# A change to a kernel

A Trainium2 kernel in raw Bass. Each change is traced through the code before it is run; then its result is given, and at the end why.

## The inputs

From the reference program:

~~~python
D_MODEL = 1024
BATCH = 1
SEQ = 512
DEPTH = 1
DEC_BATCH = 8
DEC_SEQ = 1
PAST_LEN = 4096
PAGE_SIZE = 128
D_MIX = D_MODEL
D_POOL = D_MIX // 4
D_CONV = D_MIX // 4
D_LRU = D_MIX // 2
D_IN = D_POOL + 2 * D_CONV + 2 * D_LRU
SPLITS = (D_POOL, D_POOL + D_CONV, D_POOL + 2 * D_CONV, D_POOL + 2 * D_CONV + D_LRU)
POOL_WINDOWS = (2, 4, 8, 16)
N_POOL_GROUPS = len(POOL_WINDOWS)
POOL_GROUP = D_POOL // N_POOL_GROUPS
POOL_BUF = max(POOL_WINDOWS) - 1
CONV_WIDTH = 31
CONV_BUF = CONV_WIDTH - 1
LRU_CONV_WIDTH = 4
LRU_BUF = LRU_CONV_WIDTH - 1
LRU_HEADS = 8
LRU_HEAD_DIM = D_LRU // LRU_HEADS
LRU_C = 8.0
N_EXPERTS = 32
TOP_K = 4
D_FF = D_MODEL
SWIGLU_ALPHA = 1.702
SWIGLU_LIMIT = 7.0
MOE_BLOCK = 128
RMS_EPS = 1e-6
LN_EPS = 1e-5
kernel_name = "hybrid_pool_conformer_rglru_moe_decoder_step"
~~~

The reference program's inputs, by name, type and shape:

~~~text
x_prompt: float32 [1, 512, 1024]
x_sample: float32 [8, 1, 1024]
state_pool: float32 [1, 8, 15, 256]
state_conv: float32 [1, 8, 30, 256]
state_lru_conv: float32 [1, 8, 3, 512]
state_lru_h: float32 [1, 8, 512]
c_prompt: float32 [1, 1024]
c_sample: float32 [8, 1024]
ada_w: float32 [1, 1024, 6144]
ada_b: float32 [1, 6144]
norm1_g: float32 [1, 1024]
w_in: float32 [1, 1024, 1792]
pool_w: float32 [1, 4, 64, 64]
pool_scale: float32 [1, 256]
conv_dw: float32 [1, 31, 256]
conv_b: float32 [1, 256]
conv_ln_g: float32 [1, 256]
conv_ln_b: float32 [1, 256]
lru_conv_w: float32 [1, 4, 512]
lru_conv_b: float32 [1, 512]
lru_wa: float32 [1, 8, 64, 64]
lru_ba: float32 [1, 512]
lru_wx: float32 [1, 8, 64, 64]
lru_bx: float32 [1, 512]
lru_lambda: float32 [1, 512]
w_out: float32 [1, 1024, 1024]
norm2_g: float32 [1, 1024]
router_w: float32 [1, 1024, 32]
router_b: float32 [1, 32]
moe_w_gate: float32 [1, 32, 1024, 1024]
moe_b_gate: float32 [1, 32, 1024]
moe_w_up: float32 [1, 32, 1024, 1024]
moe_b_up: float32 [1, 32, 1024]
moe_w_down: float32 [1, 32, 1024, 1024]
moe_b_down: float32 [1, 32, 1024]
final_g: float32 [1024]
~~~

## The kernel

This version passes the check below. Parts that the changes do not touch are left out, as marked.

~~~python
from contextlib import ExitStack
import concourse.bass as bass
from concourse import mybir
F32 = mybir.dt.float32
F32R = mybir.dt.float32r
I32 = mybir.dt.int32
U32 = mybir.dt.uint32
ALU = mybir.AluOpType
ACT = mybir.ActivationFunctionType
AX = mybir.AxisListType
P = 128
D = 1024
KC = D // P
SEQ, NB = 512, 8
TOK = SEQ + NB
TT = SEQ // P + 1
ROWS = [P] * (TT - 1) + [NB]
NC = NB + 1
# ... lines 19 to 22 left out
E, K, DFF = 32, 4, 1024
K_PE = 2
XTRA = 24
# ... lines 26 to 63 left out
TURNS, GATHERS = plan_turns()
# ... lines 65 to 68 left out
ALL_BLOCKS, ALL_TURNS = blocks_before(E), turns_before(E)
# ... lines 70 to 77 left out
def trunk_program(nc, x_prompt, x_sample, state_pool, state_conv, state_lru_conv, state_lru_h, c_prompt, c_sample,
# ... lines 79 to 84 left out
    def place(start, *items):
        out, at = [], base + start
        for name, shape, dt in items:
            out.append(nc.alloc_sbuf_tensor_at(name, shape, dt, offset=at))
            n = 4
            for s in shape[1:]:
                n *= s
            at += -(-n // 32) * 32
        assert at <= top, (name, at, top)
        return out, at - base
    (w_lo, w_hi), _ = place(0, ("w_lo", [P, R_LO, CH], F32R), ("w_hi", [P, R_HI, CH], F32R))
    (raw,), X0 = place(0, ("raw", [P, 12, CH], F32))
    (stack,), SEND = place(STACK_SLOTS[0] * CH * 4, ("stack", [P, 2, 4, XW], F32))
    assert SEND <= (STACK_SLOTS[-1] + 1) * CH * 4
    (ident, id4, tri, ones, iota1, pmod, prmT, etab, iota0, ecol, krow0, kcol0, bsel, cols, task_i, cT, tokv, wts, wfull,
     adab), XC = place(
        X0, ("ident", [P, P], F32), ("id4", [P, 32], F32), ("tri", [P, P], F32), ("ones", [P, P], F32), ("iota1", [P, P], F32),
        ("pmod", [P, P], F32), ("prmT", [P, 112], F32), ("etab", [P, E + XTRA], F32),
        ("iota0", [P, COLS], F32), ("ecol", [E, P], F32), ("krow0", [E, E], F32), ("kcol0", [E, 1], F32), ("bsel", [12, 12, NC], F32),
        ("cols", [P, 64], F32), ("task_i", [1, 64], I32), ("cT", [P, KC, NC], F32), ("tokv", [P, TT, K], F32),
        ("wts", [P, TT, K], F32), ("wfull", [P, TT, E], F32), ("adab", [P, 512], F32))
    A0 = XC
    (hT_hi, hT_lo), W0 = place(A0, ("hT_hi", [P, KC, TOK], F32R), ("hT_lo", [P, KC, TOK], F32R))
    (oT, oS, _), OEND = place(A0, ("oT", [P, TT - 1, 2, KC, P], F32R), ("oS", [P, KC, NB], F32), ("oS_pad", [P, KC, NB], F32))
    assert OEND <= W0
    (scr1,), _ = place(A0, ("scr1", [P, D], F32))
    (W,), Z0 = place(W0, ("W", [P, 10, TOK], F32))
    (x1,), _ = place(W0, ("x1", [P, TT, D], F32))
    PW = PB + SEQ
    (tail,), _ = place(W0, ("tail", [38, 3 * 512], F32))
    (modA, cv, cvs, lr, ng, c_all, st_pool, st_conv, st_lru, st_h, hf, mT, hs), Z1 = place(
        Z0, ("modA", [NC, 2048], F32), ("cv", [35, D_CONV], F32), ("cvs", [P, D_CONV], F32), ("lr", [8, D_LRU], F32), ("ng", [1, D], F32),
        ("c_all", [NC, D], F32), ("st_pool", [NB * PB, D_POOL], F32),
        ("st_conv", [NB * PB, 2, D_CONV], F32), ("st_lru", [NB * LB, D_LRU], F32), ("st_h", [NB, D_LRU], F32),
        ("hf", [P, 2, TOK], F32), ("mT", [P, 2 * KC, NC], F32), ("hs", [P, KC, NB], F32))
    (u_pool, a_conv, v_conv, sg_conv, x_lru, g_lru), B0 = place(
        Z0, ("u_pool", [P, 2, PB + TOK], F32), ("a_conv", [P, 2, CB + TOK], F32), ("v_conv", [P, 2, TOK], F32),
        ("sg_conv", [P, 2, TOK], F32), ("x_lru", [P, 4, LB + TOK], F32), ("g_lru", [P, 4, TOK], F32))
    (wdiag,), DEND = place(B0 - 8320, ("wdiag", [P, 2, 4, 8, 32], F32))
    assert DEND <= B0
    (bd_pool, bd_a, bd_x, modst, ng2, sT_conv, sT_pool, sT_lru, sT_h, h_tail, rc16,
     head, win_s), B1 = place(
        B0, ("bd_pool", [P, 2, P], F32), ("bd_a", [P, 4, P], F32), ("bd_x", [P, 4, P], F32), ("modst", [P, 2, P], F32), ("ng2", [P, 2, P], F32),
        ("sT_conv", [P, 2, NB * CB], F32), ("sT_pool", [P, 2, NB * PB], F32), ("sT_lru", [P, 4, NB * LB], F32),
        ("sT_h", [P, 4, NB], F32), ("h_tail", [P, 4, NB + 1], F32), ("rc16", [P, 2, 16], F32),
        ("head", [P, 16], F32), ("win_s", [P, 2, NB], F32))
    B2 = top - base - 4096 - 32
    B2 -= (base + B2) % 32
    (btab,), _ = place(B2, ("btab", [P, 2, 512], F32R))
    assert Z1 <= B0 and B1 <= B2, (Z1, B0, B1, B2)
    N0 = W0 + 6144
    (x2, g1b), XEND = place(X2_SLOTS[0] * CH * 4, ("x2", [P, TT, D], F32), ("g1b", [P, D], F32))
    (sh2b, A2b), YEND = place(X2_SLOTS[3] * CH * 4, ("sh2b", [P, D], F32), ("A2b", [P, D], F32))
    assert XEND <= (X2_SLOTS[2] + 1) * CH * 4 and YEND <= (X2_SLOTS[3] + 1) * CH * 4
    (g1s, sh2s, A2s, h2f, rw, h2T, rbb, bias_raw), R0 = place(
        N0, ("g1s", [NB, D], F32), ("sh2s", [NB, D], F32), ("A2s", [NB, D], F32), ("h2f", [P, 2, D], F32),
        ("rw", [P, KC, E], F32), ("h2T", [P, KC, P], F32), ("rbb", [P, E], F32), ("bias_raw", [P, 2, 512], F32))
    (logit, hot, hotr, mask, pp, rowm, tmpE4, v8, i8, i8f, smallE, choice, rows_i, task_n, task_f, slot1, slot_hot,
     task_hot, xsel, xsel2, idx_f, krow, kcol, over, under, onehot, rankc), R1 = place(
        A0, ("logit", [P, TT, E], F32), ("hot", [P, TT, K, E], F32), ("hotr", [P, TT, K, E], F32),
        ("mask", [P, TT, E], F32), ("pp", [P, TT, E], F32), ("rowm", [P, TT, E], F32), ("tmpE4", [P, K, E], F32),
        ("v8", [P, TT, 8], F32), ("i8", [P, TT, 8], U32), ("i8f", [P, TT, 8], F32), ("smallE", [P, 8, E], F32),
        ("choice", [P, TT, K], F32), ("rows_i", [P, TT, K], I32), ("task_n", [P, TT, K], I32),
        ("task_f", [P, TT, K], F32), ("slot1", [P, TT, K], F32), ("slot_hot", [P, TT * K, P], F32),
        ("task_hot", [P, TT * K, COLS], F32), ("xsel", [P, XTRA, E], F32), ("xsel2", [P, XTRA, E], F32),
        ("idx_f", [P, COLS], F32), ("krow", [E, E], F32), ("kcol", [E, 1], F32), ("over", [E, E], F32),
        ("under", [E, E], F32), ("onehot", [E, E], F32), ("rankc", [E, 1], F32))
    assert R0 <= B2 and R1 <= W0, (R0, R1, A0, B2, W0)
    (glu, act_t, aT, xa, xb, yst_a), M0 = place(
        A0, ("glu", [P, 3, 512], F32), ("act_t", [P, 3, 512], F32), ("aT", [P, 3, 4, P], F32), ("xa", [P, KC, P], F32),
        ("xb", [P, KC, P], F32), ("yst_a", [P, 3, 512], F32))
    (xc, yst_b), M1 = place(W0, ("xc", [P, KC, 32], F32), ("yst_b", [P, 2, 512], F32))
    (xrow, raw2, sel, gidx, sidx, sunit, qunit, gcur0, scur0, scur1), M2 = place(
        N0, ("xrow", [P, 2, D], F32), ("raw2", [P, NBUF - 12, CH], F32), ("sel", [P, P], F32R),
        ("gidx", [P, COLS], I32), ("sidx", [P, COLS], I32), ("sunit", [P, COLS, 2], I32), ("qunit", [P, 15, 2], I32), ("gcur0", [P, 1], I32),
        ("scur0", [P, 1], I32), ("scur1", [P, 1], I32))
    scur, xt = (scur0, scur1), (xa, xb, xc)
# ... lines 162 to 170 stand in the diff
    h2_d = nc.dram_tensor("h2_scratch", (TOK, D), F32).ap()
    y_d = nc.dram_tensor("y_scratch", (TOK * K * 2, 512), F32).ap()
    ctx = ExitStack()
    with ctx:
        psum = ctx.enter_context(nc.psum_tensor("psum", [P, 8, 512], F32))
        bk = [psum[:, i, :] for i in range(8)]
        def pair(i):
            return psum[:, i:i + 2, 0:TOK // 2]
        def two(ap):
            return ap.rearrange("p (h n) -> p h n", h=2)
        def sem(name):
            return ctx.enter_context(nc.semaphore(name))
        raw_full = [sem(f"raw_full{i}") for i in range(R_LO)]
        hi_done, lo_done, chunk_used = sem("hi_done"), sem("lo_done"), sem("chunk_used")
        m_full = [sem(f"m_full{i}") for i in range(NBUF)]
        m_used = sem("m_used")
        adab_loaded, bias_loaded = sem("adab_loaded"), sem("bias_loaded")
        c_loaded, x_loaded, prm_loaded, bd_zero = sem("c_loaded"), sem("x_loaded"), sem("prm_loaded"), sem("bd_zero")
        consts_done, pool_chain, dve_chain, act_chain = (
            sem("consts_done"), sem("pool_chain"), sem("dve_chain"), sem("act_chain"))
        cT_ps, cT_done, prm_ps, prm_done, st_ps = (
            sem("cT_ps"), sem("cT_done"), sem("prm_ps"), sem("prm_done"), sem("st_ps"))
        pads_done, silu_done = sem("pads_done"), sem("silu_done")
        ada_ev, modT_ps, modT_done = sem("ada_ev"), sem("modT_ps"), sem("modT_done")
        ss1_done, xn_done = sem("ss1_done"), sem("xn_done")
        xT_ps, h1_act, hT_done, xs_ps = sem("xT_ps"), sem("h1_act"), sem("hT_done"), sem("xs_ps")
        z_ps, z_ev = sem("z_ps"), sem("z_ev")
        xc_done, gates_ps, gates_done, lru_cols, lru_sqrt = (
            sem("xc_done"), sem("gates_ps"), sem("gates_done"), sem("lru_cols"), sem("lru_sqrt"))
        mix_done, sq_done, centered, ln_var, ln_sd, ln_pre, ln_sig = (
            sem("mix_done"), sem("sq_done"), sem("centered"), sem("ln_var"), sem("ln_sd"), sem("ln_pre"), sem("ln_sig"))
        pool_in, pool_ps, oT_done = sem("pool_in"), sem("pool_ps"), sem("oT_done")
        conv_done, tail_ps, pool_d_done, tail_out, old_rows = (
            sem("conv_done"), sem("tail_ps"), sem("pool_d_done"), sem("tail_out"), sem("old_rows"))
        mod_out, bc_loaded, rs_loaded = [sem("mod_out0"), sem("mod_out1")], sem("bc_loaded"), sem("rs_loaded")
        ada_sc, cvs_zero, stack_sp, stack_pl, conv_ps, conv_ev, wdiag_done = (
            sem("ada_sc"), sem("cvs_zero"), sem("stack_sp"), sem("stack_pl"), sem("conv_ps"), sem("conv_ev"), sem("wdiag_done"))
        x2_loaded, wo_ps, x2_done, x2_spill = sem("x2_loaded"), sem("wo_ps"), sem("x2_done"), sem("x2_spill")
        sd2_done, h2_ready, h2_spill, h2T_ps, h2T_done, logit_ps = (
            sem("sd2_done"), sem("h2_ready"), [sem("h2_spill0"), sem("h2_spill1")], sem("h2T_ps"), sem("h2T_done"), sem("logit_ps"))
        exp_in, exp_done, o_split, mu_ps, pp_done, slots_done, idx_ps, tables_done = (
            sem("exp_in"), sem("exp_done"), sem("o_split"), sem("mu_ps"), sem("pp_done"), sem("slots_done"),
            sem("idx_ps"), sem("tables_done"))
        tail_read = sem("tail_read")
        x_rows = [sem("x_rows0"), sem("x_rows1")]
        xt_ps, xg_a, xg_d, sel_done = sem("xt_ps"), sem("xg_a"), sem("xg_d"), sem("sel_done")
        glu_done, u_done, act_done, at_ps, aT_a = (
            sem("glu_done"), sem("u_done"), sem("act_done"), sem("at_ps"), sem("aT_a"))
# ... lines 219 to 229 stand in the diff
            return prmT[:, 70 + 8 * m + row:70 + 8 * m + row + 1]
        WO_BANK = (6, 4)
        N1G = 102
        EPS, LNEPS, SSQ, RSTD, SP8, SAVE, SSQ2, SD2, WCOL = 0, 1, 2, 8, 14, 30, 32, 44, 50
        sp_2, sp_m4, half_ba, half_bx = (cols[:, SP8 + 4 * i:SP8 + 4 * i + 4] for i in range(4))
        def decay(m):
            return W[:, 8 + m, :] if m < 2 else g_lru[:, m - 2, :]
        def halves(ap):
# ... lines 238 to 240 left out
        def z_wait(eng, z):
            if z % 2:
                eng.wait_ge(chunk_used, C_WIN + z // 2 + 1)
            else:
                eng.wait_ge(z_ps, z // 2 + 1)
# ... lines 246 to 265 left out
            return bk[banks[WIDTH[s]][b]][:, 0:8 * w]
        def down_bank(s, b):
            w = BLOCKS[WIDTH[s]][b]
            banks = D_EARLY if s < E - 1 and WIDTH[s + 1] == 5 else D_BANKS[WIDTH[s]]
            return bk[banks[b]][:, 0:8 * w]
        def y_uses(b):
            return len(range(b, ALL_BLOCKS, Y_BUFS))
        def yst(b):
# ... lines 274 to 282 stand in the diff
                eng.wait_ge(chunk_used, C_WOUT + WOUT)
            else:
                eng.wait_ge(wo_ps, t + 1)
        def by_tile(ap):
            return ap[:, 0:SEQ].rearrange("p (t c) -> p t c", c=P), ap[:, SEQ:TOK]
        block = ctx.enter_context(nc.Block())
        @block.sync
        def _(sp):
            sp.dma_start(c_all[0:NB, :], c_sample).then_inc(c_loaded, 16)
            sp.dma_start(c_all[NB:NC, :], c_prompt).then_inc(c_loaded, 16)
# ... lines 293 to 304 left out
            for c in range(ADA_A):
                load(c, ada[:, 4 * (c % 2):4 * (c % 2) + 4, (c // 2) * 512:(c // 2 + 1) * 512])
                if c == 1:
                    sp.dma_start(x1[:, 0:TT - 1, :], x_prompt[0].rearrange("(t p) d -> p t d", p=P))\
                        .then_inc(x_loaded, 16)
                    sp.dma_start(x1[0:NB, TT - 1, :], x_sample.rearrange("b s d -> (b s) d")).then_inc(x_loaded, 16)
            for i, w in enumerate(WIN_ORDER):
# ... lines 312 to 324 left out
            sp.dma_start(x2[0:NB, TT - 1, :], x_sample.rearrange("b s d -> (b s) d")).then_inc(x2_loaded, 16)
            sp.wait_ge(mod_out[0], 192)
            sp.wait_ge(mod_out[1], 192)
            for dst, src in ((g1b, 0), (sh2b, 1), (A2b, 2)):
                sp.dma_start(dst[:, :], mod_d[NB:NC, src * D:(src + 1) * D].to_broadcast([P, D])).then_inc(bc_loaded, 16)
# ... lines 330 to 332 left out
            for dst, src in ((g1s, 0), (sh2s, 1), (A2s, 2)):
                sp.dma_start(dst[:, :], mod_d[0:NB, src * D:(src + 1) * D]).then_inc(rs_loaded, 16)
            sp.dma_start(rw[:, :, :], router_w[0].rearrange("(k p) e -> p k e", p=P)).then_inc(rs_loaded, 16)
            sp.dma_start(rbb[:, :], router_b.to_broadcast([P, E])).then_inc(rs_loaded, 16)
            for r in range(4):
                h = slice(512 * (r // 2), 512 * (r // 2) + 512)
# ... lines 339 to 377 left out
            def extra(q):
# ... lines 379 to 382 left out
            n = extras(sp, extra)
            sp.wait_ge(m_used, 372)
            sp.wait_ge(x2_spill, 16 * TT)
            sp.wait_ge(mod_out[0], 256)
            sp.wait_ge(mod_out[1], 256)
            for u in range(TT):
                sp.dma_start(x2e[0:ROWS[u], u, :], x2_d[u * P:u * P + ROWS[u], :]).then_inc(e_loaded, 16)
            sp.dma_start(g2b[:, :], mod_d[NB:NC, 3 * D:4 * D].to_broadcast([P, D])).then_inc(e_loaded, 16)
            sp.dma_start(fgb[:, :], final_g.rearrange("(a n) -> a n", a=1).to_broadcast([P, D])).then_inc(e_loaded, 16)
            sp.dma_start(bdn[:, :], moe_b_down[0]).then_inc(e_loaded, 16)
# ... lines 393 to 412 stand in the diff
            def link(ins):
                n_chain[0] += 1
                ins.then_inc(pool_chain, 1)
                g.wait_ge(pool_chain, n_chain[0])
            g.memset(bd_pool[:, :, :], 0.0)
            g.memset(bd_a[:, :, :], 0.0)
            g.memset(bd_x[:, :, :], 0.0).then_inc(bd_zero, 1)
# ... lines 420 to 423 left out
            link(g.memset(cols[:, EPS:EPS + 1], RMS_EPS))
            link(g.memset(cols[:, LNEPS:LNEPS + 1], LN_EPS))
            link(g.memset(cols[:, SSQ:SSQ + 6], 1.0))
            for j, w in ((0, 2), (1, 8)):
                link(g.memset(cols[0:64, WCOL + j:WCOL + j + 1], 1.0 / w))
                link(g.memset(cols[64:P, WCOL + j:WCOL + j + 1], 0.5 / w))
                link(g.memset(cols[0:64, WCOL + 2 + j:WCOL + 3 + j], float(w)))
                link(g.memset(cols[64:P, WCOL + 2 + j:WCOL + 3 + j], 2.0 * w))
# ... lines 432 to 447 left out
            link(g.memset(ident[:, :], 0.0))
            link(g.affine_select(out=ident[:, :], in_=ident[:, :], compare_op=ALU.not_equal, fill=1.0, base=0,
                                 pattern=[[-1, P]], channel_multiplier=1))
            for r in range(4):
                link(g.tensor_copy(id4[32 * r:32 * r + 32, :], ident[32 * r:32 * r + 32, 32 * r:32 * r + 32]))
# ... lines 453 to 456 left out
            link(g.iota(tokv[:, :, :], pattern=[[P * K, TT], [1, K]], base=1, channel_multiplier=K,
                        allow_small_or_imprecise_dtypes=True))
            g.affine_select(out=tokv[:, TT - 1, :], in_=tokv[:, TT - 1, :], compare_op=ALU.is_gt, fill=0.0,
                            base=NB, pattern=[[0, K]], channel_multiplier=-1).then_inc(consts_done, 1)
# ... lines 461 to 479 left out
            for t in range(TT):
                g.wait_ge(x2_done, 2 * t + 2)
                g.dma_start(x2_d[t * P:t * P + ROWS[t], :], x2[0:ROWS[t], t, :]).then_inc(x2_spill, 16)
# ... lines 483 to 485 left out
            h2_last, y_last, yq_last = g.to_reg(TOK - 1), g.to_reg(TOK * K * 2 - 1), g.to_reg(TOK * K * 4 - 1)
# ... lines 487 to 492 left out
            def gather(n):
                col, rows, _ = GATHERS[n]
# ... lines 495 to 499 left out
            def scatter(s):
                unit = unit_of(ORDER[s])
                for b, w in enumerate(BLOCKS[WIDTH[s]]):
# ... lines 503 to 516 left out
            for s in range(E):
                for n, _, _, _ in TURNS[s + 1]:
# ... lines 519 to 524 left out
            def index(dst, src, at_, q):
                g.tensor_copy(dst[:, :], src).then_inc(cur_done, 1)
                g.wait_ge(cur_done, q * 3 + at_)
                g.sem_inc(cur_set, 1)
            def extra(q):
                g.wait_ge(xt_ps, q + ALL_TURNS)
                index(gcur0, gidx[:, bass.ds(q + MAIN, 1)], 1, q)
                rows_from(xrow[:, 0, :], gcur0[:, 0:1], P, x_rows[0])
                for b in range(2):
                    g.wait_ge(y_a, q * 2 + (ALL_BLOCKS + b + 1))
                    index(scur[b], sunit[:, bass.ds(q + MAIN, 1), b], b + 2, q)
                    rows_to(y_d, scur[b][:, 0:1], y_last, yst(X_BUFS[b]), y_out[X_BUFS[b]])
# ... lines 537 to 542 stand in the diff
            ac = nc.scalar
            n_chain = [0]
            def link(ins):
                n_chain[0] += 1
                ins.then_inc(act_chain, 1)
                act.wait_ge(act_chain, n_chain[0])
            def hi(c):
                slot, use = slot_of(c)
# ... lines 551 to 554 left out
                ac.activation(hi_slot(c), raw[:, slot, :], ACT.Copy).then_inc(hi_done, 1)
            loads = [0]
            def load_p(dst, src):
                act.dma_start(dst, src).then_inc(prm_loaded, 16)
                loads[0] += 1
            def small_loads():
# ... lines 561 to 583 left out
                for j in range(2):
                    q = slice(64 * j, 64 * j + 64)
# ... lines 586 to 588 left out
                assert loads[0] == PRM_LOADS
            act.wait_ge(c_loaded, 32)
            ac.activation(modA[0:NC, 0:D], c_all[:, :], ACT.Sigmoid).then_inc(silu_done, 1)
            small_loads()
            def small_parameters():
                act.wait_ge(prm_ps, 1)
                link(ac.activation(prmT[:, 0:110], bk[6][:, 0:110], ACT.Copy))
                act.wait_ge(st_ps, 1)
                ac.activation(sT_pool[:, :, :].rearrange("p a b -> p (a b)"), bk[5][:, 0:240], ACT.Copy)
                ac.activation(sT_lru[:, :, :].rearrange("p a b -> p (a b)"), bk[5][:, 240:336], ACT.Copy)
                ac.activation(sT_h[:, :, :].rearrange("p a b -> p (a b)"), bk[5][:, 336:368], ACT.Copy)
                link(ac.activation(sT_conv[:, :, :].rearrange("p a b -> p (a b)"), bk[7][:, 0:480], ACT.Copy))
                link(ac.activation(cols[:, SP8:SP8 + 4], prmT[:, 77:78 + 24:8], ACT.Abs))
                ac.activation(cols[:, SP8 + 4:SP8 + 8], cols[:, SP8:SP8 + 4], ACT.Exp, scale=-1.0).then_inc(prm_done, 1)
            def squares():
                act.wait_ge(x_loaded, 32)
                act.wait_ge(consts_done, 1)
                for t in range(TT):
                    link(ac.activation(scr1[0:ROWS[t], :], x1[0:ROWS[t], t, :], ACT.Square,
                                       accum_out=cols[0:ROWS[t], SSQ + t:SSQ + t + 1]))
                ac.activation(cols[:, RSTD:RSTD + TT], cols[:, SSQ:SSQ + TT], ACT.Sqrt, scale=1.0 / D,
                              bias=cols[:, EPS:EPS + 1]).then_inc(ss1_done, 1)
            for n in range(4):
# ... lines 612 to 614 left out
                for j in range(4):
                    last = ac.activation(modA[:, 512 * n + P * j:512 * n + P * j + P], bk[n % 2][32 * j:32 * j + NC, 0:P],
                                         ACT.Copy)
# ... lines 618 to 624 left out
            for k in range(KC):
# ... lines 626 to 628 left out
                ac.activation(hf[:, k % 2, 0:SEQ], bk[3 + k % 2], ACT.Identity, scale=mT[:, KC + k, NB:NC],
                              bias=mT[:, k, NB:NC])\
# ... lines 631 to 650 left out
            def roots(m):
                ac.activation(W[:, 2 + m % 2, :], W[:, 2 + m % 2, :], ACT.Sqrt, scale=0.25).then_inc(lru_sqrt, 1)
            def evict(i):
                for j in range(2):
                    tile_ = 2 * WIN_ORDER[i] + j
                    src = z_tile()
                    if tile_ >= 10:
                        if i == 3:
                            act.wait_ge(conv_ps, 2)
                        ac.activation(two(g_lru[:, tile_ - 10, :]), src, ACT.Gelu_apprx_tanh).then_inc(z_ev, 1)
                    elif tile_ >= 6:
                        ac.activation(two(x_lru[:, tile_ - 6, LB:LB + TOK]), src, ACT.Copy).then_inc(z_ev, 1)
                    elif tile_ >= 4:
                        ac.activation(two(sg_conv[:, tile_ - 4, :]), src, ACT.Tanh, scale=0.5).then_inc(z_ev, 1)
                    elif tile_ >= 2:
                        ac.activation(two(v_conv[:, tile_ - 2, :]), src, ACT.Copy, scale=0.5).then_inc(z_ev, 1)
                    else:
                        ac.activation(two(u_pool[:, tile_, PB:PB + TOK]), src, ACT.Copy).then_inc(z_ev, 1)
# ... lines 669 to 683 left out
            for m in range(2):
                act.wait_ge(centered, m + 1)
                act.wait_ge(mix_done, m + 2)
                ac.activation(W[:, 8 + m, :], W[:, 6 + m, :], ACT.Square).then_inc(sq_done, 1)
            evict(5)
            act.wait_ge(ln_var, 1)
            ac.activation(two(W[:, 8, :]), pair(6), ACT.Sqrt, scale=1.0 / D_CONV,
                          bias=cols[:, LNEPS:LNEPS + 1]).then_inc(ln_sd, 1)
# ... lines 692 to 696 left out
            def ada_rows(n):
# ... lines 698 to 700 left out
                ac.activation(modst[:, n % 2, :], bk[n % 2][:, 0:P], ACT.Copy).then_inc(ada_ev, 1)
            ada_rows(0)
            for m in range(2):
                act.wait_ge(ln_pre, m + 1)
                ac.activation(W[:, 8 + m, :], W[:, 6 + m, :], ACT.Tanh, scale=0.5).then_inc(ln_sig, 1)
            ada_rows(1)
            for m in range(2):
                act.wait_ge(pool_ps, m + 1)
                ac.activation(two(sg_conv[:, m, :]), pair(4 + 2 * m), ACT.Copy, scale=cvp(34, m)).then_inc(pool_in, 1)
# ... lines 710 to 720 left out
            ac.activation(tail[0:23, 0:256], bk[0][0:23, 0:256], ACT.Copy)
            ac.activation(tail[0:38, 256:512], bk[0][0:38, 256:512], ACT.Copy)
            ac.activation(tail[0:11, 512:1024], bk[1][0:11, :], ACT.Copy)
            ac.activation(tail[0:9, 1024:1536], bk[2][0:9, :], ACT.Copy).then_inc(tail_read, 1)
            act.wait_ge(tail_read, 1)
            for dst, src in ((pool_p[0, 0], tail[0:15, 0:256]), (pool_s[0, :, PB - 1, :], tail[15:23, 0:256]),
# ... lines 727 to 729 left out
                act.dma_start(dst, src).then_inc(tail_out, 16)
            def sq2(t, n):
                r = ROWS[t]
                act.wait_ge(x2_done, 2 * t + n + 1)
                link(ac.activation(bk[1][0:r, :], x2[0:r, t, 512 * n:512 * n + 512], ACT.Square,
                                   accum_out=cols[0:r, SSQ2 + 2 * t + n:SSQ2 + 2 * t + n + 1]))
            for t in range(TT):
                r = ROWS[t]
# ... lines 738 to 740 left out
                link(ac.activation(cols[0:r, c2:c2 + 1], cols[0:r, c2:c2 + 1], ACT.Identity,
                                   bias=cols[0:r, c2 + 1:c2 + 2]))
                ac.activation(cols[0:r, SD2 + t:SD2 + t + 1], cols[0:r, c2:c2 + 1], ACT.Sqrt, scale=1.0 / D,
                              bias=cols[0:r, EPS:EPS + 1]).then_inc(sd2_done, 1)
# ... lines 745 to 749 left out
                ac.activation(h2T[:, :, 0:r], psum[:, 2:4, :].rearrange("p a (k r) -> p (a k) r", k=4)[:, :, 0:r],
                              ACT.Copy).then_inc(h2T_done, 1)
            act.wait_ge(exp_in, 1)
            ac.activation(wts[:, :, :], wts[:, :, :], ACT.Exp).then_inc(exp_done, 1)
            act.wait_ge(tail_out, 128)
            def gated(end, banks):
                act.wait_ge(m_used, end)
                for b, bank in enumerate(banks):
                    ac.activation(glu[:, b, 0:bank.shape[1]], bank, ACT.Gelu_apprx_sigmoid).then_inc(glu_done, 1)
            def x_low(x, rows, count):
                act.wait_ge(xt_ps, count)
                ac.activation(x[:, 0:4, 0:rows], bk[6].rearrange("p (k n) -> p k n", k=4)[:, :, 0:rows], ACT.Copy)\
                    .then_inc(xg_a, 1)
            def y_rows(s):
                act.wait_ge(m_used, down_end(s + 1))
                for b, w in enumerate(BLOCKS[WIDTH[s]]):
# ... lines 766 to 768 left out
                    ac.activation(yst(n % Y_BUFS)[:, 0:8 * w], down_bank(s, b), ACT.Copy).then_inc(y_a, 1)
            def a_turned(blocks, before, q=None):
                for b, w in enumerate(blocks):
                    act.wait_ge(at_ps, before + b + 1 if q is None else q * 2 + (before + b + 1))
                    ac.activation(aT[:, b, 0:w // 16, :].rearrange("p a b -> p (a b)"), bk[T_BANKS[b]][:, 0:8 * w], ACT.Copy)\
# ... lines 774 to 776 left out
            for s in range(E):
                gated(gate_end(s), [bank_of(G_BANKS, s, b) for b in range(len(BLOCKS[WIDTH[s]]))])
                for n, _, rows, x in TURNS[s + 1]:
# ... lines 780 to 784 left out
            last = ALL_BLOCKS - 1
            act.wait_ge(y_out[last % Y_BUFS], 16 * (last // Y_BUFS))
            ac.activation(yst(last % Y_BUFS), down_bank(E - 1, 0), ACT.Copy).then_inc(y_a, 1)
            def extra(q):
                x_low(xa, P, q + (ALL_TURNS + 1))
                gated(q * 12 + (12 * E + 4), (bk[4], bk[5]))
                a_turned((64, 64), ALL_BLOCKS, q)
                act.wait_ge(m_used, q * 12 + (12 * E + 12))
# ... lines 793 to 819 stand in the diff
            v = nc.vector
            n_chain = [0]
            def mark(ins):
                n_chain[0] += 1
                ins.then_inc(dve_chain, 1)
                return n_chain[0]
            def link(ins):
                dve.wait_ge(dve_chain, mark(ins))
# ... lines 828 to 831 left out
            def constants():
                u, w1, w2, w3 = (cols[:, SP8 + 4 * i:SP8 + 4 * i + 4] for i in (1, 2, 3, 0))
# ... lines 834 to 848 left out
                for m in range(2):
                    link(v.tensor_scalar(rc16[:, m, :], iota1[:, 0:16], cols[:, WCOL + 2 + m:WCOL + 3 + m], None, ALU.min))
                    link(v.reciprocal(rc16[:, m, :], rc16[:, m, :]))
            dve.wait_ge(silu_done, 1)
            v.tensor_tensor(c_all[:, :], c_all[:, :], modA[0:NC, 0:D], ALU.mult).then_inc(cT_ps, 1)
# ... lines 854 to 857 left out
            link(v.reciprocal(cols[:, RSTD:RSTD + TT], cols[:, RSTD:RSTD + TT]))
            for t in range(TT):
                r = ROWS[t]
                v.tensor_scalar(x1[0:r, t, :], x1[0:r, t, :], cols[0:r, RSTD + t:RSTD + t + 1], None, ALU.mult)\
# ... lines 862 to 871 left out
            link(v.tensor_tensor(hs[:, :, :], bk[5][:, 0:KC * NB].rearrange("p (k b) -> p k b", k=KC),
                                 mT[:, 8:16, 0:NB], ALU.mult))
            link(v.tensor_tensor(hs[:, :, :], hs[:, :, :], mT[:, 0:8, 0:NB], ALU.add))
# ... lines 875 to 888 left out
            def short_conv(m):
                dve.wait_ge(z_ev, (5, 6, 11, 12)[m])
                o = W[:, m % 2, :]
                S = sT_lru[:, m, :].rearrange("p (b r) -> p b r", b=NB)
                link(v.tensor_scalar(o[:, 0:SEQ], x_lru[:, m, 0:SEQ], lrp(0, m), lrp(4, m), ALU.mult, ALU.add))
                link(v.tensor_scalar(o[:, SEQ:TOK], S[:, :, 0], lrp(0, m), lrp(4, m), ALU.mult, ALU.add))
                for k in range(1, LW):
# ... lines 896 to 898 left out
                    ins = v.scalar_tensor_tensor(o[:, SEQ:TOK], sam, lrp(k, m), o[:, SEQ:TOK], ALU.mult, ALU.add)
                    if k < LW - 1:
                        link(ins)
                ins.then_inc(xc_done, 1)
            def before_root(m):
# ... lines 904 to 906 left out
                v.tensor_scalar(cols[:, SAVE + m % 2:SAVE + m % 2 + 1], ii[:, 0:1], 0.5, None, ALU.mult)
# ... lines 908 to 1121 left out
            link(v.tensor_tensor(hotr[:, :, :, :], hot[:, :, :, :],
                                 rowm[:, :, :].unsqueeze(2).to_broadcast([P, TT, K, E]), ALU.mult))
# ... lines 1124 to 1130 left out
            link(v.tensor_tensor(slot_hot[:, :, :], iota1[:, :].unsqueeze(1).to_broadcast([P, TT * K, P]),
                                 flat(slot1).to_broadcast([P, TT * K, P]), ALU.is_equal))
            link(v.tensor_tensor(task_hot[:, :, :], iota0[:, :].unsqueeze(1).to_broadcast([P, TT * K, COLS]),
                                 flat(task_f).to_broadcast([P, TT * K, COLS]), ALU.is_equal))
            v.tensor_tensor(task_hot[:, :, :], task_hot[:, :, :],
                            flat(tokv).to_broadcast([P, TT * K, COLS]), ALU.mult).then_inc(slots_done, 1)
# ... lines 1137 to 1139 left out
            link(v.tensor_reduce(etab[:, E:E + XTRA], xsel[:, :, :], AX.X, ALU.add))
            dve.wait_ge(ids_ps, 1)
            link(v.tensor_copy(etab[:, 0:E], bk[6][:, 0:E]))
            link(v.tensor_copy(task_i[:, 0:E + XTRA], etab[0:1, :]))
            dve.wait_ge(exp_done, 1)
            total = choice[:, :, 0:1]
            link(v.tensor_reduce(total.rearrange("p t a -> p (t a)"), wts[:, :, :], AX.X, ALU.add))
            link(v.reciprocal(total, total))
            link(v.tensor_tensor(wts[:, :, :], wts[:, :, :], total.to_broadcast([P, TT, K]), ALU.mult))
            for t in range(TT):
                w4 = tmpE4[:, :, :]
                link(v.tensor_tensor(w4, hot[:, t, :, :], wts[:, t, :].unsqueeze(2).to_broadcast([P, K, E]), ALU.mult))
# ... lines 1152 to 1173 left out
            def clipped(end, banks):
                dve.wait_ge(m_used, end)
                for b, bank in enumerate(banks):
                    v.tensor_scalar(act_t[:, b, 0:bank.shape[1]], bank, 8.0, -6.0, ALU.min, ALU.max).then_inc(u_done, 1)
            def activate(blocks, before, q=None):
                for b, w in enumerate(blocks):
                    dve.wait_ge(u_done, before + b + 1 if q is None else q * 2 + (before + b + 1))
                    dve.wait_ge(glu_done, before + b + 1 if q is None else q * 2 + (before + b + 1))
                    v.scalar_tensor_tensor(act_t[:, b, 0:8 * w], glu[:, b, 0:8 * w], GLU_MAX, act_t[:, b, 0:8 * w],
                                           ALU.min, ALU.mult).then_inc(act_done, 1)
# ... lines 1184 to 1189 left out
            for s in range(E):
# ... lines 1191 to 1193 left out
                activate(BLOCKS[WIDTH[s]], blocks_before(s))
                for n, _, rows, x in TURNS[s + 1]:
                    x_high(xt[x], rows, n + 1)
            def extra(q):
                dve.wait_ge(sel_done, q + E)
                bias_rows(etab[:, bass.ds(q + E, 1)])
                x_high(xa, P, q + (ALL_TURNS + 1))
                clipped(q * 12 + (12 * E + 8), (bk[0], bk[1]))
# ... lines 1202 to 1231 stand in the diff
            def three(out, lhi, llo, rhi, rlo, start, stop):
                mm(out, lhi, rhi, start=start, stop=False)
                mm(out, lhi, rlo, start=False, stop=False)
                return mm(out, llo, rhi, start=False, stop=stop)
            def turn(out, src, rows):
                return nc.tensor.transpose(out, src, ident[0:rows, 0:rows])
            pe.wait_ge(consts_done, 1)
            pe.wait_ge(cT_ps, 1)
# ... lines 1240 to 1242 left out
            def small_parameters():
# ... lines 1244 to 1250 left out
                for r in range(4):
                    for mg in range(8):
                        q = slice(32 * r, 32 * r + 8)
                        last = mm(bk[6][32 * r:32 * r + 32, 128 + 8 * mg:136 + 8 * mg],
                                  cvs[q, 32 * mg:32 * mg + 32], ident[q, q], start=True, stop=True)
# ... lines 1256 to 1269 left out
            def ada_block(n, c):
                outs = [bk[n % 2][32 * j:32 * j + NC, 0:P] for j in range(4)]
# ... lines 1272 to 1279 left out
                for j in range(4):
                    mm(outs[j], bsel[:, n, :], adab[0:12, P * j:P * j + P], start=True, stop=False)
                for kh in range(2):
                    slot, use = slot_of(c + kh)
                    pe.wait_ge(raw_full[slot], 16 * (use + 1))
                    for k in range(4):
                        for j in range(4):
                            last = mm(outs[j], cT[:, 4 * kh + k, :], raw[:, slot, 512 * k + P * j:512 * k + P * j + P],
# ... lines 1288 to 1300 left out
            for k in range(KC):
                last = turn(bk[5][:, NB * k:NB * k + NB], x1[0:NB, TT - 1, k * P:k * P + P], NB)
# ... lines 1303 to 1309 left out
            def first_tile():
                whi, wlo = wide(hi_slot(C_WIN)), wide(w_lo[:, SLOT[C_WIN], :])
                pe.wait_ge(hi_done, 1)
                outs = [psum[:, h, 0:TOK // 2] for h in range(2)]
                qs = [slice(TOK // 2 * h, TOK // 2 * h + TOK // 2) for h in range(2)]
                for k in range(KC):
                    pe.wait_ge(hT_done, k + 1)
                    for h in range(2):
                        mm(outs[h], whi[:, k, 0:P], hT_hi[:, k, qs[h]], start=(k == 0), stop=False)
# ... lines 1319 to 1482 left out
            mm(bk[4][:, 0:E], ones[0:E, :], over[:, :], start=True, stop=True).then_inc(ranks_ps, 1)
            pe.wait_ge(keys_done, 2)
            mm(bk[6][:, 0:E], ecol[:, :], onehot[:, :], start=True, stop=True).then_inc(ids_ps, 1)
# ... lines 1486 to 1507 left out
            def products(out, w, x, weights, start, stop):
                for g4 in range(128 // w):
                    last = mm(out[w * g4:w * g4 + w, :], x, weights[:, 8 * w * g4:8 * w * g4 + 8 * w],
                              start=start, stop=stop)
                return last
            def project(mat, outs, widths, parts, slot0, full):
                for out, w in zip(outs, widths):
                    bias(out, mat, w)
                for j in range(4):
                    slot = (slot0 + j) % NBUF
                    pe.wait_ge(m_full[slot], full(j))
                    for size in (64, 32)[::(1, -1)[j % 2]]:
                        for kk in range(2):
                            for out, w, (x, at_) in zip(outs, widths, parts):
                                if w == size:
                                    last = products(out, w, x[:, 2 * j + kk, at_:at_ + w], buf(slot)[:, D * kk:D * kk + D],
                                                    False, j == 3 and kk == 1)
                    last.then_inc(m_used, 1)
            def down(outs, widths, slot0, full):
                for j in range(4):
                    slot = (slot0 + j) % NBUF
                    pe.wait_ge(m_full[slot], full(j))
                    for size in (64, 32)[::(1, -1)[j % 2]]:
                        for kk in range(2):
                            k = 2 * j + kk
                            for b, (out, w) in enumerate(zip(outs, widths)):
                                n = w // 16
                                if w == size:
                                    last = products(out, w, aT[:, b, k % n, w * (k // n):w * (k // n) + w],
                                                    buf(slot)[:, D * kk:D * kk + D], k == 0, k == KC - 1)
                    last.then_inc(m_used, 1)
            def turn_act(widths):
                for b, w in enumerate(widths):
# ... lines 1541 to 1551 left out
            for s in range(E):
# ... lines 1553 to 1564 left out
                for n, _, rows, _ in TURNS[s + 1]:
# ... lines 1566 to 1570 left out
                pe.wait_ge(act_done, before + len(widths))
# ... lines 1572 to 1574 left out
            pe.wait_ge(y_a, ALL_BLOCKS - 1)
            pe.wait_ge(aT_a, ALL_BLOCKS)
            c0 = first_chunk(E)
            down([down_bank(E - 1, 0)], (64,), c0, full_at(c0))
            def extra(q):
# ... lines 1580 to 1584 left out
                pe.wait_ge(y_a, q * 2 + ALL_BLOCKS)
                turn_rows(0, P, q * 16 + 16 * (len(range(0, ALL_TURNS, 2)) + 1), q * 2 + ALL_BLOCKS, q + ALL_TURNS)
                pe.wait_ge(xg_a, q + (ALL_TURNS + 1))
                pe.wait_ge(xg_d, q + (ALL_TURNS + 1))
                pe.wait_ge(sel_done, q + (E + 1))
                both = [(xa, 0), (xa, 64)]
                project(0, (bk[4], bk[5]), (64, 64), both, 12, full(0))
                project(1, (bk[0], bk[1]), (64, 64), both, 16, full(4))
                pe.wait_ge(act_done, q * 2 + (ALL_BLOCKS + 2))
# ... lines 1594 to 1617 stand in the diff
        "ada_w", "ada_b", "norm1_g", "w_in", "pool_w", "pool_scale", "conv_dw", "conv_b", "conv_ln_g", "conv_ln_b",
        "lru_conv_w", "lru_conv_b", "lru_wa", "lru_ba", "lru_wx", "lru_bx", "lru_lambda", "w_out", "norm2_g",
        "router_w", "router_b", "moe_w_gate", "moe_b_gate", "moe_w_up", "moe_b_up", "moe_w_down", "moe_b_down",
        "final_g"]
_OUTS = [(1, SEQ, D), (NB, 1, D), (1, 1, PB, D_POOL), (1, 1, CB, D_CONV), (1, 1, LB, D_LRU), (1, 1, D_LRU),
         (1, NB, PB, D_POOL), (1, NB, CB, D_CONV), (1, NB, LB, D_LRU), (1, NB, D_LRU)]
def kernel(**inputs):
    import numpy as np
# ... lines 1626 to 1633 left out
    for i, shape in enumerate(_OUTS):
# ... lines 1635 to 1637 left out
    return tuple(r.results[0][f"out_{i}"] for i in range(len(_OUTS)))
~~~

## The check

Each version is built for the chip and then run in the instruction-level simulator with its race detector on. The run must end, and the outputs must be finite and agree with the reference within bounds. A version can fail by a data race, a semaphore race, a deadlock, NaN or inf, wrong values, a read of memory that it has not written, or a refusal by the build. The simulator fills memory that was never written with NaN and refuses most reads of bytes that still belong to an earlier tile.

## Change 1, to the kernel above

~~~diff
--- before.py
+++ after.py
@@ -162,9 +162,13 @@
     assert M0 <= W0 and M1 <= N0 and M2 <= B2, (M0, W0, M1, N0, M2, B2)
     (x2e, g2b, fgb, bdn, g2s, WT, diag), T0 = place(
         6 * CH * 4, ("x2e", [P, TT, D], F32), ("g2b", [P, D], F32), ("fgb", [P, D], F32), ("bdn", [E, D], F32),
-        ("g2s", [NB, D], F32), ("WT", [E, TT, P], F32), ("diag", [P, 2, K_PE, P], F32))
-    (acc, out_t, sq_e), T1 = place(0, ("acc", [P, 2, D], F32), ("out_t", [P, 2, D], F32), ("sq_e", [P, D], F32))
-    (yrow,), G1 = place(A0, ("yrow", [P, 2, K, D], F32))
+        ("g2s", [NB, D], F32), ("WT", [E, TT, P], F32), ("diag", [P, TT, K_PE, P], F32))
+    (acc, out_t, sq_e), T1 = place(0, ("acc", [P, 2, D], F32), ("out_t", [P, TT, D], F32), ("sq_e", [P, D], F32))
+    (yrow_a,), G1 = place(A0, ("yrow_a", [P, 2, K, D], F32))
+    (_, yrow_b), G2 = place(N0, ("xrow_pad", [P, 2, D], F32), ("yrow_b", [P, 3, K, D], F32))
+    assert G2 <= M2
+    TAIL = (TT - 1,) + tuple(range(TT - 1))
+    yrow = (yrow_b[:, 0, :, :], yrow_a[:, 0, :, :], yrow_a[:, 1, :, :], yrow_b[:, 1, :, :], yrow_b[:, 2, :, :])
     assert T0 <= 12 * CH * 4 and T1 <= 6 * CH * 4 and G1 <= W0
     mod_d = nc.dram_tensor("mod_scratch", (NC, 4 * D), F32).ap()
     x2_d = nc.dram_tensor("x2_scratch", (TT * P, D), F32).ap()
@@ -219,11 +223,10 @@
         y_a, cur_done, cur_set, units_done = sem("y_a"), sem("cur_done"), sem("cur_set"), sem("units_done")
         y_out = [sem(f"y_out{i}") for i in range(5)]
         keys_done, ranks_ps, ids_ps = sem("keys_done"), sem("ranks_ps"), sem("ids_ps")
-        e_loaded, WT_ps, WT_done, yb_ps, fetched, fetched2, acc_done, out_ready, out_sent = (
-            sem("e_loaded"), sem("WT_ps"), sem("WT_done"), sem("yb_ps"), sem("fetched0"),
-            sem("fetched1"), sem("acc_done"), sem("out_ready"), sem("out_sent"))
+        e_loaded, WT_ps, WT_done, yb_ps, acc_done, out_ready, out_sent = (
+            sem("e_loaded"), sem("WT_ps"), sem("WT_done"), sem("yb_ps"), sem("acc_done"), sem("out_ready"), sem("out_sent"))
+        fetched = [sem(f"fetched{i}") for i in range(TT)]
         sde_done, diag_done, rows_summed = sem("sde_done"), sem("diag_done"), sem("rows_summed")
-        out_sent2 = sem("out_sent2")
         def cvp(row, m):
             return prmT[:, 35 * m + row:35 * m + row + 1]
         def lrp(row, m):
@@ -274,9 +277,12 @@
             return yst_a[:, b, :] if b < 3 else yst_b[:, b - 3, :]
         def extras(eng, cycle):
             n = eng.value_load(task_i[0:1, N_AT:N_AT + 1], min_val=0, max_val=XTRA)
-            with eng.Fori(0, XTRA) as q:
-                with eng.If(q < n):
-                    cycle(q)
+            with eng.Fori(0, XTRA // 4) as q:
+                with eng.If(q * 4 < n):
+                    cycle(q * 4)
+                    for more in range(1, 4):
+                        with eng.If(q * 4 + more < n):
+                            cycle(q * 4 + more)
             return n
         def wo_wait(eng, t):
             if t == TT - 1:
@@ -393,20 +399,16 @@
             sp.dma_start(g2s[:, :], mod_d[0:NB, 3 * D:4 * D]).then_inc(e_loaded, 16)
             for b in range(5):
                 sp.wait_ge(y_out[b], n * 16 + 16 * y_uses(b) if b in X_BUFS else 16 * y_uses(b))
-            for t in range(TT):
-                if t >= 2:
-                    sp.wait_ge(yb_ps, t - 1)
-                    sp.wait_ge(rows_summed, t - 1)
-                sp.dma_start(yrow[0:ROWS[t], t % 2, :, :],
+            for i, t in enumerate(TAIL):
+                sp.dma_start(yrow[i][0:ROWS[t], :, :],
                              y_d[t * P * K * 2:(t * P + ROWS[t]) * K * 2, :].rearrange("(p j h) d -> p j (h d)", j=K, h=2))\
-                    .then_inc([fetched, fetched2][t % 2], 16)
-            for t in range(TT):
-                sp.wait_ge(out_ready, t + 1)
+                    .then_inc(fetched[i], 16)
+            for i, t in enumerate(TAIL):
+                sp.wait_ge(out_ready, i + 1)
                 dst = y_prompt[0].rearrange("(t p) d -> t p d", p=P)[t] if t < TT - 1 else \
                     y_sample.rearrange("b s d -> (b s) d")
-                sp.dma_start(dst, out_t[0:ROWS[t], t % 2, :]).then_inc([out_sent, out_sent2][t % 2], 16)
-            sp.wait_ge(out_sent, 48)
-            sp.wait_ge(out_sent2, 32)
+                sp.dma_start(dst, out_t[0:ROWS[t], i, :]).then_inc(out_sent, 16)
+            sp.wait_ge(out_sent, 16 * TT)
         @block.gpsimd
         def _(g):
             n_chain = [0]
@@ -537,6 +539,11 @@
             g.wait_ge(xt_ps, ALL_TURNS)
             g.wait_ge(x_rows[0], 16 * len(range(0, ALL_TURNS, 2)))
             extras(g, extra)
+            g.wait_ge(e_loaded, 16 * (TT + 4))
+            for i, t in enumerate(TAIL):
+                A = acc[0:ROWS[t], i % 2, :]
+                g.wait_ge(rows_summed, i + 1)
+                g.tensor_tensor(A, A, x2e[0:ROWS[t], t, :], ALU.add).then_inc(acc_done, 1)
             g.wait_ge(old_rows, 48)
         @block.scalar
         def _(act):
@@ -793,27 +800,22 @@
                 for b in range(2):
                     act.wait_ge(y_out[X_BUFS[b]], q * 16 + 16 * y_uses(X_BUFS[b]))
                     ac.activation(yst(X_BUFS[b]), bk[2 + b], ACT.Copy).then_inc(y_a, 1)
-            extras(act, extra)
             act.wait_ge(WT_ps, 1)
             ac.activation(WT[:, 0:4, :].rearrange("p a b -> p (a b)"), bk[0][0:E, :], ACT.Copy)
             ac.activation(WT[:, 4, :], bk[1][0:E, 0:P], ACT.Copy).then_inc(WT_done, 1)
-            def diagonals(t):
+            for i, t in enumerate(TAIL):
                 r = ROWS[t]
                 for j in range(K_PE):
-                    ac.activation(diag[0:r, t % 2, j, 0:r], ident[0:r, 0:r], ACT.Copy, scale=wts[0:r, t, j:j + 1])\
+                    ac.activation(diag[0:r, i, j, 0:r], ident[0:r, 0:r], ACT.Copy, scale=wts[0:r, t, j:j + 1])\
                         .then_inc(diag_done, 1)
-            diagonals(0)
-            diagonals(1)
-            for t in range(TT):
+            extras(act, extra)
+            for i, t in enumerate(TAIL):
                 r = ROWS[t]
-                act.wait_ge(acc_done, t + 1)
-                link(ac.activation(sq_e[0:r, :], acc[0:r, t % 2, :], ACT.Square,
-                                   accum_out=cols[0:r, SSQ + t:SSQ + t + 1]))
-                ac.activation(cols[0:r, RSTD + t:RSTD + t + 1], cols[0:r, SSQ + t:SSQ + t + 1], ACT.Sqrt,
+                act.wait_ge(acc_done, i + 1)
+                link(ac.activation(sq_e[0:r, :], acc[0:r, i % 2, :], ACT.Square,
+                                   accum_out=cols[0:r, SSQ + i:SSQ + i + 1]))
+                ac.activation(cols[0:r, RSTD + i:RSTD + i + 1], cols[0:r, SSQ + i:SSQ + i + 1], ACT.Sqrt,
                               scale=1.0 / D, bias=cols[0:r, EPS:EPS + 1]).then_inc(sde_done, 1)
-                if t + 2 < TT:
-                    act.wait_ge(yb_ps, t + 1)
-                    diagonals(t + 2)
             act.wait_ge(tail_out, 128)
         @block.vector
         def _(dve):
@@ -1202,30 +1204,29 @@
                 activate((64, 64), ALL_BLOCKS, q)
             extras(dve, extra)
             dve.wait_ge(e_loaded, 16 * (TT + 4))
-            for t in range(TT):
-                r, b = ROWS[t], t % 2
-                g2 = g2b if t < TT - 1 else g2s
-                A = acc[0:r, b, :]
-                dve.wait_ge([fetched, fetched2][b], 16 * (t // 2 + 1))
-                dve.wait_ge(yb_ps, t + 1)
-                for j in range(K_PE, K):
-                    for n in range(2):
-                        q = slice(512 * n, 512 * n + 512)
-                        other = bk[2 + 2 * b + n][0:r, :] if j == K_PE else A[:, q]
-                        ins = v.scalar_tensor_tensor(A[:, q], yrow[0:r, b, j, q], wts[0:r, t, j:j + 1], other,
-                                                     ALU.mult, ALU.add)
-                        if n == 1:
-                            link(ins)
-                v.tensor_tensor(A, A, g2[0:r, :], ALU.mult).then_inc(rows_summed, 1)
-                dve.wait_ge(rows_summed, t + 1)
-                v.tensor_tensor(A, A, x2e[0:r, t, :], ALU.add).then_inc(acc_done, 1)
-                dve.wait_ge(sde_done, t + 1)
-                rs = cols[0:r, RSTD + t:RSTD + t + 1]
+            def combine(i, t):
+                r = ROWS[t]
+                A = acc[0:r, i % 2, :]
+                dve.wait_ge(fetched[i], 16)
+                dve.wait_ge(yb_ps, i + 1)
+                b = 2 * (i % 4)
+                link(v.scalar_tensor_tensor(two(A), two(yrow[i][0:r, K_PE, :]), wts[0:r, t, K_PE:K_PE + 1],
+                                            psum[0:r, b:b + 2, :], ALU.mult, ALU.add))
+                for j in range(K_PE + 1, K):
+                    link(v.scalar_tensor_tensor(A, yrow[i][0:r, j, :], wts[0:r, t, j:j + 1], A, ALU.mult, ALU.add))
+                v.tensor_tensor(A, A, (g2b if t < TT - 1 else g2s)[0:r, :], ALU.mult).then_inc(rows_summed, 1)
+            def finish(i, t):
+                r = ROWS[t]
+                dve.wait_ge(sde_done, i + 1)
+                rs = cols[0:r, RSTD + i:RSTD + i + 1]
                 link(v.reciprocal(rs, rs))
-                if t >= 2:
-                    dve.wait_ge([out_sent, out_sent2][b], 16 * (t // 2))
-                v.scalar_tensor_tensor(out_t[0:r, b, :], A, rs, fgb[0:r, :], ALU.mult, ALU.mult)\
+                v.scalar_tensor_tensor(out_t[0:r, i, :], acc[0:r, i % 2, :], rs, fgb[0:r, :], ALU.mult, ALU.mult)\
                     .then_inc(out_ready, 1)
+            for i, t in enumerate(TAIL):
+                combine(i, t)
+                if i:
+                    finish(i - 1, TAIL[i - 1])
+            finish(TT - 1, TAIL[TT - 1])
         @block.tensor
         def _(pe):
             mm = nc.tensor.matmul
@@ -1594,24 +1595,26 @@
                 turn_act((64, 64))
                 pe.wait_ge(aT_a, q * 2 + (ALL_BLOCKS + 2))
                 down((bk[2], bk[3]), (64, 64), 20, full(8))
-            extras(pe, extra)
+            pe.wait_ge(act_done, ALL_BLOCKS)
             for t in range(TT):
                 out = bk[0][0:E, t * P:t * P + P] if t < 4 else bk[1][0:E, 0:P]
                 last = turn(out, wfull[:, t, :], P)
             last.then_inc(WT_ps, 1)
             pe.wait_ge(WT_done, 1)
+            extras(pe, extra)
             pe.wait_ge(e_loaded, 16 * (TT + 4))
-            for t in range(TT):
+            pe.wait_ge(diag_done, K_PE * TT)
+            for i, t in enumerate(TAIL):
                 r = ROWS[t]
-                pe.wait_ge([fetched, fetched2][t % 2], 16 * (t // 2 + 1))
-                pe.wait_ge(diag_done, K_PE * (t + 1))
-                if t >= 2:
-                    pe.wait_ge(acc_done, t - 1)
+                if i == 4:
+                    pe.wait_ge(rows_summed, 1)
+                outs = [bk[2 * (i % 4) + n][0:r, :] for n in range(2)]
                 for n in range(2):
-                    out, q = bk[2 + 2 * (t % 2) + n][0:r, :], slice(512 * n, 512 * n + 512)
-                    mm(out, WT[:, t, 0:r], bdn[:, q], start=True, stop=False)
+                    mm(outs[n], WT[:, t, 0:r], bdn[:, 512 * n:512 * n + 512], start=True, stop=False)
+                pe.wait_ge(fetched[i], 16)
+                for n in range(2):
                     for j in range(K_PE):
-                        last = mm(out, diag[0:r, t % 2, j, 0:r], yrow[0:r, t % 2, j, q], start=False,
+                        last = mm(outs[n], diag[0:r, i, j, 0:r], yrow[i][0:r, j, 512 * n:512 * n + 512], start=False,
                                   stop=(j == K_PE - 1))
                 last.then_inc(yb_ps, 1)
 _INS = ["x_prompt", "x_sample", "state_pool", "state_conv", "state_lru_conv", "state_lru_h", "c_prompt", "c_sample",
~~~

### Trace

1. The hunks in order.
- Placement: `diag` grows to TT slots, `out_t` to TT slots; `yrow` becomes five views over `yrow_a` (A0) and `yrow_b` (N0, behind `xrow_pad`); `TAIL` = (4,0,1,2,3).
- Semaphores: five `fetched[i]`; `out_sent2` goes.
- `extras`: 6 trips of up to four nested `If` cycles.
- Sync tail: five `yrow` loads without the `yb_ps` and `rows_summed` waits; stores on one `out_sent`.
- GpSimd: takes the `x2e` add into `acc`, increments `acc_done`.
- ScalarE: `WT` copies (banks 0, 1) and all `diag` writes move before `extras`; columns indexed by i.
- VectorE: `combine` and `finish`, staggered; banks 2*(i%4), +1.
- TensorE: `wfull` turns move before `extras`, behind `act_done >= ALL_BLOCKS`; tail uses banks 0 to 7; the `acc_done` wait is replaced by `rows_summed >= 1` at i == 4.

2. Space. `raw[:, slot, 512*k+...]` with k up to 3 suggests CH = 2048, so a slot is 8192 bytes and 6 slots are 49152; the definition is left out. T1: 8192 + 20480 + 4096 = 32768, inside. T0 above slot 6: `x2e` 20480, four tensors of 4096 = 16384, `WT` 5·128·4 = 2560, `diag` 5·2·128·4 = 5120; total 44544 against 49152, with 4608 spare. G1: 32768 against `hT_hi` + `hT_lo` = 2·8·520·4 = 33280. G2 − N0 = 8192 + 49152 = 57344; M2 − N0 is 8192 + (NBUF−12)·8192 plus tables. The `slot0` values 12, 16, 20 with four chunks each point to NBUF of at least 18 being plausible, but NBUF is left out and the assert cannot be formed.

3. Where `WT` and `diag` lie. `WT` starts at 49152 + 36864 = 86016 and ends at 88576; `diag` runs 88576 to 93696. Slot 10 of `raw` is 81920 to 90112, slot 11 is 90112 to 98304. `raw` has 12 slots and `raw2` has NBUF − 12, so `buf(slot)` for slots below 12 appears to be `raw`, the expert weight ring; its definition is left out. Both tensors alias ring slots 10 and 11.

4. Do the moved ScalarE writes collide with the ring? They follow `act.wait_ge(WT_ps, 1)`. TensorE issues the turns after `down([down_bank(E - 1, 0)], (64,), c0, full_at(c0))`, the last main reader of the ring. The Trainium skill, page "PSUM — Partial Sum Buffer", states that matmuls start and complete in program order, so `WT_ps` on the last turn covers every earlier weight read, and each of those waited on `m_full`. The extra cycles start at slots 12, 16, 20, taken `% NBUF`: 12 to 23. With NBUF 24 these are `raw2`; with a smaller NBUF down to 18 they wrap to slots 0 to 5 at most. Neither reaches 10 or 11.

5. Banks 0 and 1 for the moved turns. Earlier readers: `clipped` on VectorE and `gated` on ScalarE, both upstream of `act_done`, which `activate` raises after waiting on `u_done` and `glu_done`. `pe.wait_ge(act_done, ALL_BLOCKS)` covers them. `a_turned` reads are covered by `pe.wait_ge(aT_a, ALL_BLOCKS)`. `y_rows` reads are covered up to `y_a >= ALL_BLOCKS - 1`. The last one, `ac.activation(yst(last % Y_BUFS), down_bank(E - 1, 0), ...)`, is not waited on. If that bank were 0 or 1 the turn would overwrite it. `D_BANKS` is left out. With n = 0 the old code went straight from that `down` to the same turns with no wait, and the extra cycle puts its down products in banks 2 and 3, which suggests the bank is neither; the printed lines show no fault. `pe.wait_ge(WT_done, 1)` precedes `extras`, so `project(1, (bk[0], bk[1]), ...)` follows the copies.

6. `wts` and `wfull` read earlier. VectorE writes them before its expert loop; `act_done` comes later through the `link` chain, and ScalarE inherits the order through `WT_ps`. Closed.

7. The tail matmuls now use banks 0, 1, 4 to 7, and the first matmul no longer waits on `fetched`. Trip i = 0 writes banks 0, 1 after `e_loaded >= 144`; sync issues those loads after `m_used >= 372`. With n > 0, `clipped` last read banks 0, 1 before `act_done`, awaited in the cycle. Trip i = 1 writes banks 2, 3, last read by `ac.activation(yst(X_BUFS[b]), bk[2 + b], ...)` in the last extra cycle, or by the final `down_bank` copy. Trip 0 contains `pe.wait_ge(fetched[0], 16)`; that load follows the five `y_out` waits, whose scatters wait on `y_a`. So every `y_a` copy precedes trips 1 to 4. Trip 0 itself stands before that wait, safe under the same condition as step 5. Banks 4 to 7: `glu_done`, `xg_a`, `xg_d`, `aT_a` were awaited. Trip i = 4 reuses banks 0, 1 after `rows_summed >= 1`, raised after the linked PSUM read of `combine(0)`.

8. `yrow` loads. `yrow_b` covers `raw2` from its start, perhaps not `sel` (G2 <= M2). The loads follow `y_out[b] >= n*16 + ...`, which implies the last down matmuls finished, hence all ring reads. The gathers and scatters that read the index tables at the end of M2 are already complete. `yrow_a` covers the same A0 bytes as before. Each view is loaded once on its own semaphore.

9. `acc` reuse, VectorE order: c0, c1, f0, c2, f1, c3, f2, c4, f3, f4. `combine(2)` writes `acc[:, 0]`, last touched by GpSimd's add (i = 0), ScalarE's square, and `finish(0)`. `finish(0)` waits `sde_done >= 1`; the square is linked and followed `acc_done >= 1`. That closes both other engines. The final instruction of `finish(0)` reads `acc[0:8, 0]` and increments `out_ready`, on which VectorE never waits; the next VectorE instruction writes that buffer. The waits between are `fetched[2]` and `yb_ps >= 3`; neither depends on `out_ready`. The old code had a whole tile of linked instructions between this read and the next write to the same half; the new order removes them. The same holds for f1/c3 and f2/c4. The skill page "VectorE: DVE Perf Modes" warns about same-engine read-after-write; on write-after-read it gives no measurement, and the PSUM page calls the queue strict FIFO, which is issue order, not completion. The kernel's own `sq_e` and `w4` patterns link such pairs. No semaphore orders this pair on any schedule.

10. GpSimd add: all operands in SBUF, fp32, partition 0 start; it waits `rows_summed >= i+1` and `e_loaded`. Legal. `combine` has one PSUM input spanning two banks. No cycle: `finish(i-1)` needs only `combine(i-1)`, GpSimd and ScalarE.

11. Counts. `diag_done` reaches 10, awaited in full; `out_sent` awaited only at 80; `out_t` slots are written once. `extras` visits q = 0..n−1 in order; whether the builder accepts nested `If` with `q * 4 + more`, the Trainium skill does not say.

12. Weighing. Cross-engine accesses close, given the left-out bank and slot tables. The one unordered pair shown is the read of `acc` in `finish(i-1)` against the write in `combine(i+1)`, on one engine. In the old loop each overwritten VectorE read was followed by a completion wait, and here none is. The forecast is a data race on `acc`, first at f0/c2; a pass follows if the detector takes engine order as enough.

Verdict before the run: it fails with a data race (chance of passing: 45 in 100).

### Result

The version failed with a data race.

~~~text
RaceCondition: Single-core race (core 0)
WRITE(acc_180) without proper synchronization with prior op READ(acc_180) which is DVE instruction #508, but this WRITE is only synchronized with DVE instructions through #507.
Prior Instruction I-5269 : DVE TensorScalarPtr wait:S[dve_chain]>=276 out=[dt.float32@out_t_181_set:[[5120, 8], [1, 1024]]] in=[dt.float32@acc_180_set:[[2048, 8], [1, 1024]], dt.float32@cols_66_set+8:[[64, 8], [1, 1]], dt.float32@fgb_175_set:[[1024, 8], [1, 1024]]] op0=AluOpType.mult reverse0=False op1=AluOpType.mult reverse1=False apply_transpose=False is_tensor_scalar_addr=False is_scalar_tensor_tensor=True is_tensor_tensor_scan=False negate_second_output=False  update:S[out_ready]++1
Current Instruction I-5272 : DVE TensorScalarPtr wait:S[yb_ps]>=3 out=[dt.float32@acc_180_set:[[2048, 128], [1, 1024]]] in=[dt.float32@yrow_a_183_set+6144:[[8192, 128], [1, 1024]], dt.float32@wts_70_set+6:[[20, 128], [1, 1]], dt.float32@psum_set+2048:[[4096, 128], [1, 1024]]] op0=AluOpType.mult reverse0=False op1=AluOpType.add reverse1=False apply_transpose=False is_tensor_scalar_addr=False is_scalar_tensor_tensor=True is_tensor_tensor_scan=False negate_second_output=False  update:S[dve_chain]++1
~~~

## Trying a fix

Step 9 found this at f0/c2: DVE #508, the `out_ready` instruction of `finish(0, 4)`, reads 8 rows of `acc`; I-5272, with `yb_ps` >= 3, is the first write of `combine(2, 1)`, synchronized only through #507. c3 and c4 repeat it; each needs a completion wait.

~~~diff
--- before.py
+++ after.py
@@ -1210,4 +1210,6 @@
                 dve.wait_ge(fetched[i], 16)
                 dve.wait_ge(yb_ps, i + 1)
+                if i >= 2:
+                    dve.wait_ge(out_ready, i - 1)
                 b = 2 * (i % 4)
                 link(v.scalar_tensor_tensor(two(A), two(yrow[i][0:r, K_PE, :]), wts[0:r, t, K_PE:K_PE + 1],
~~~

Before `combine(i)` with i >= 2, exactly i - 1 `finish` calls have issued, so the wait covers the last reader of that `acc` half: counts 1, 2, 3 for c2, c3, c4. It needs only earlier VectorE instructions and adds no deadlock. GpSimd and ScalarE accesses are already ordered through `sde_done`. What remains is a fault the first one hid, in banks 6 and 7 at i == 3 or in the unlinked `acc_done` increments. A pass is likely. Chance of passing: 86 in 100.

The patched version passed the check.

The run confirms that waits at 1, 2 and 3 on `out_ready` satisfy the check at all three reuses of `acc`, though the patched version was not run on a chip. The patch cures the fault and keeps every part of the change. Waiting for `out_ready` at the end of `finish` would also do. The doubts about banks 6 and 7 and `acc_done` brought no failure.

## Why change 1 failed

The rule comes from the message: this write to `acc` needs proper synchronization with the earlier read, even on the same engine. Before the change, the next tile's completion waits on later VectorE instructions (its `link` waits and its wait on `rows_summed`) stood between the read and the overwrite. The checker likely counts those as covering earlier instructions.

The Trainium skill, "VectorE: DVE Perf Modes", reports stale data for a same-engine read-after-write. The pair here is a write after a read, and no run here shows whether a chip would be harmed by it.

The trace in hindsight. The forecast was right, by the true cause: step 9 named it.

Step 9 is false in "`sq_e` and `w4` patterns link such pairs": the `sq_e` link orders successive writes and the `accum_out` read, not a read before an overwrite. The reader of `w4` is left out, so that half of the claim has no printed support.

Step 7 misstates the banks in "now use banks 0, 1, 4 to 7": the old loop used banks 2 to 5, the new one uses 0 to 7, so the added banks are 0, 1, 6 and 7.

Step 3 is loose in "Both tensors alias ring slots 10 and 11": by its own offsets `WT` lies in slot 10 alone, and only `diag` reaches slot 11.

Steps 2, 3, 4, 5, 7 and 8 rested on left-out CH, NBUF, `buf` and `D_BANKS`. The patched version changes none of these and passes, so they, the G2 assert and the nested `If` brought no failure in this build and simulator run. Step 12's doubt is settled: engine order does not satisfy the detector for this VectorE pair.

To carry over. When a loop over a two-slot buffer is staggered so that the last read of a slot directly precedes the next write of it on the same engine, check that a wait or an explicit drain before the write covers the completion of the read, for example a wait on the semaphore that the read increments, or on one that a later compute instruction of the same engine increments.
